# A change to a kernel

A Trainium2 kernel in raw Bass. Each change is traced through the code before it is run; then its result is given, and at the end why.

## The inputs

From the reference program:

~~~python
D_MODEL = 1024
BATCH = 1
SEQ = 128
DEPTH = 1
DEC_BATCH = 1
DEC_SEQ = 256
PAST_LEN = 128
GRID_W = 64
N_HEADS = 16
QK_NOPE_DIM = 64
QK_ROPE_DIM = 32
V_DIM = 64
Q_LORA = 384
KV_LORA = 256
ROPE_BASE = 10000.0
Q_BLOCK = 128
ATTN_SCALE = 1.0 / math.sqrt(QK_NOPE_DIM + QK_ROPE_DIM)
CONV_C = D_MODEL
CONV_K = 31
CONV_PAD = CONV_K // 2
N_EXPERTS = 64
TOP_K = 8
N_GROUPS = 8
TOPK_GROUPS = 4
EXPERT_FF = 256
ROUTED_SCALE = 2.5
EPS = 1e-6
N_MOD = 6
IN_COLS = Q_LORA + KV_LORA + QK_ROPE_DIM + 2 * CONV_C + 2 * D_MODEL
SPLITS = [Q_LORA, Q_LORA + KV_LORA, Q_LORA + KV_LORA + QK_ROPE_DIM,
          Q_LORA + KV_LORA + QK_ROPE_DIM + 2 * CONV_C]
kernel_name = "hybrid_mla_conformer_moe_dit_step"
_drawn_inputs = setup_inputs
def setup_inputs(seed: int = 0) -> dict:
    key = jax.random.key(seed)
    ks = iter(jax.random.split(key, 40))
    def nrm(shape, scale=1.0):
        return jax.random.normal(next(ks), shape, jnp.float32) * scale
    def gain(shape):
        return 1.0 + 0.05 * jax.random.normal(next(ks), shape, jnp.float32)
    L, D = DEPTH, D_MODEL
    return {
        'x_prompt': nrm((BATCH, SEQ, D)),
        'x_sample': nrm((DEC_BATCH, DEC_SEQ, D)),
        'cache_ckv': nrm((DEC_BATCH, L, PAST_LEN, KV_LORA)),
        'cache_krope': nrm((DEC_BATCH, L, PAST_LEN, QK_ROPE_DIM)),
        'c': nrm((DEC_BATCH, D)),
        'c_ctx': nrm((D,)),
        'mod_w': nrm((L, D, N_MOD * D), 0.5 * D ** -0.5),
        'mod_b': nrm((L, N_MOD * D), 0.02),
        'norm1_g': gain((L, D)),
        'w_in': nrm((L, D, IN_COLS), D ** -0.5),
        'q_norm_g': gain((L, Q_LORA)),
        'w_uq': nrm((L, Q_LORA, N_HEADS * (QK_NOPE_DIM + QK_ROPE_DIM)), Q_LORA ** -0.5),
        'kv_norm_g': gain((L, KV_LORA)),
        'w_ukv': nrm((L, KV_LORA, N_HEADS * (QK_NOPE_DIM + V_DIM)), KV_LORA ** -0.5),
        'w_o_attn': nrm((L, N_HEADS * V_DIM, D), (N_HEADS * V_DIM) ** -0.5),
        'conv_w': nrm((L, CONV_K, CONV_C), CONV_K ** -0.5),
        'conv_b': nrm((L, CONV_C), 0.02),
        'conv_ln_g': gain((L, CONV_C)),
        'conv_ln_b': nrm((L, CONV_C), 0.02),
        'w_pw2': nrm((L, CONV_C, D), CONV_C ** -0.5),
        'w_out': nrm((L, D, D), D ** -0.5),
        'norm2_g': gain((L, D)),
        'router_w': nrm((L, D, N_EXPERTS), D ** -0.5),
        'router_bias': nrm((L, N_EXPERTS), 0.01),
        'exp_w_gate': nrm((L, N_EXPERTS, D, EXPERT_FF), D ** -0.5),
        'exp_w_up': nrm((L, N_EXPERTS, D, EXPERT_FF), D ** -0.5),
        'exp_w_down': nrm((L, N_EXPERTS, EXPERT_FF, D), EXPERT_FF ** -0.5),
        'sh_w_gate': nrm((L, D, EXPERT_FF), D ** -0.5),
        'sh_w_up': nrm((L, D, EXPERT_FF), D ** -0.5),
        'sh_w_down': nrm((L, EXPERT_FF, D), EXPERT_FF ** -0.5),
        'final_g': gain((D,)),
    }
def setup_inputs(seed=0):
    import zlib
    import numpy as np
    out = dict(_drawn_inputs(seed))
    spreads = {}
    factors = {'cache_ckv': 3.012,
     'cache_krope': 4.772,
     'q_norm_g': 8.0,
     'conv_b': 4.098,
     'conv_ln_g': 2.872,
     'conv_ln_b': 4.268}
    for name, (base, spread) in spreads.items():
        noise = np.random.default_rng([zlib.crc32(name.encode()), seed]).standard_normal(out[name].shape)
        drawn = base * np.exp(spread * noise) if base else spread * noise
        out[name] = __import__('jax').numpy.asarray(drawn.astype(out[name].dtype))
    for name, factor in factors.items():
        out[name] = (out[name] * factor).astype(out[name].dtype)
    return out
~~~

## The kernel

This version passes the check below. Parts that the changes do not touch are left out, as marked.

~~~python
from contextlib import ExitStack
import concourse.bass as bass
from concourse import mybir
F32 = mybir.dt.float32
F32R = mybir.dt.float32r
I32 = mybir.dt.int32
ALU = mybir.AluOpType
ACT = mybir.ActivationFunctionType
AX = mybir.AxisListType.X
P = 128
D = 1024
KD = D // P
NT = 3
T = NT * P
# ... lines 15 to 19 left out
LATW = QL + KVL + RD
CK = 31
PAD = CK // 2
CW = 400
ZW = CW + CK - 1
NE, FF, TOPK, NG = 64, 256, 8, 8
EPS = 1e-6
ROUNDS = T // P
NJ = ROUNDS * NE
BIG = float(1 << 20)
IW = 2048
NRAW, NHL = 4, 3
UNROLL = 8
NO_TOKEN = 4096
TAIL_SUMS = 4 * NT + 4
def constants():
    import numpy as np
    i = np.arange(P)
    parts = {"ident": np.eye(P), "before": (i[:, None] < i[None, :]), "ones": np.ones((P, P)),
             "slot": np.broadcast_to((i % 8 * 16 + i // 8)[None, :], (P, P))}
    pos = np.arange(2 * P)
    inv = (np.float32(10000.0) ** (-np.arange(8, dtype=np.float32) / np.float32(8))).astype(np.float32)
    ang = np.stack([(pos // 64).astype(np.float32)[:, None] * inv,
                    (pos % 64).astype(np.float32)[:, None] * inv], axis=1).reshape(2, P, 16)
    parts["cos"] = np.cos(ang).transpose(1, 0, 2).reshape(P, 32)
    parts["sin"] = np.sin(ang).transpose(1, 0, 2).reshape(P, 32)
    parts["token"] = i[:, None] + P * np.arange(NT)[None, :]
    at, n = {}, 0
    for k, v in parts.items():
        at[k] = (n, n + v.shape[1])
        n += v.shape[1]
    return np.concatenate([np.asarray(v, np.float32) for v in parts.values()], axis=1), at
def front_items():
    it = [("mod", 0, k) for k in range(KD)]
    it += [("lat", b, h) for b in range(2) for h in range(2)]
    it += [("conv", j) for j in range(KD)]
    it += [("gate", j) for j in range(KD)]
    it += [("uq", b) for b in range(3)]
    it += [("uk",), ("uv",)]
    it += [("mod", s, k) for s in (1, 2) for k in range(KD)]
    it += [("wo", j) for j in range(4)]
    it += [("pw2", j) for j in range(4)]
# ... lines 62 to 68 stand in the diff
        g += [("ca", j), ("cg", j)]
        if j == 1:
            g += [("qnT", c) for c in range(3)] + [("ckT", c) for c in range(2)]
    g += [("gl", j) for j in range(16)]
    g += [("uq", b, t) for b in range(3) for t in range(NT)]
    g += [("krT",)]
    g += [("uk", i) for i in range(8)]
    g += [("uv", kt, b) for kt in range(4) for b in range(2)]
    g += [("qT", h) for h in range(H)]
    front = g
    g = []
    for h in range(H + 3):
        if h < H and h % KD == 0:
            g += [("mod", 1 + h // KD)]
        if h < H:
            g += [("s", h, t) for t in range(NT)]
        if h >= 4 and h % 2 == 0:
            g += [("pv", (h - 4) // 2)]
        if 2 <= h < H + 2:
            g += [("pT", h - 2, 0), ("pT", h - 2, 1)]
    attention = g
    g = []
    g += [("wo", 0), ("wo", 1), ("mean",), ("wo", 2), ("wo", 3), ("var",)]
    g += [("wo", j) for j in range(4, KD)]
    g += [("pw2", j) for j in range(KD)]
    g += [("wout", b, t) for b in range(2) for t in range(NT)]
    g += [("h2T", 0, 0), ("h2T", 0, 1), ("h2T", 1, 0), ("rt", 0), ("h2T", 1, 1), ("rt", 1), ("rt", 2), ("shgu", 0)]
    g += [("h2T", 2, 0), ("shgu", 1), ("h2T", 2, 1), ("pos",), ("shgu", 2), ("list", 0), ("total",), ("shT", 0)]
    g += [("list", 1), ("shT", 1), ("shT", 2)]
    return front, attention, g
def psum_use():
    use, of_bank = {}, [[] for _ in range(8)]
    def take(g, b):
        if g is not None:
            use[g] = (b, len(of_bank[b]))
            of_bank[b].append(g)
    front, attention, back = psum_groups()
    for i, g in enumerate(front):
        take(g, i % 8)
    held = len(front) % 8
    others, at = [(held + 1 + i) % 8 for i in range(7)], 0
    for g in attention:
        if g[0] == "mod":
# ... lines 112 to 125 left out
def hybrid_step(nc, x_prompt, x_sample, cache_ckv, cache_krope, c, c_ctx, mod_w, mod_b, norm1_g, w_in,
# ... lines 127 to 131 left out
    item_no = {n: i for i, n in enumerate(items)}
    NI = len(items)
    cuts = [i for i, n in enumerate(items) if n[0] != "mod"]
# ... lines 135 to 137 left out
    with ExitStack() as ctx:
# ... lines 139 to 141 left out
        def sem(name):
            return ctx.enter_context(nc.semaphore(name))
# ... lines 144 to 153 left out
        vt = sb("vt", [P, 64], A + 3.625)
        cwt = sb("cwt", [P, KD * CK], A + 3.875)
# ... lines 156 to 168 left out
        hTh = sb("hTh", [P, KD, T], A + 41, F32R)
        hTl = sb("hTl", [P, KD, T], A + 53, F32R)
        lat = sb("lat", [P, NT + 1, LATW], A + 65)
        sgc = sb("sgc", [P, 2, T], A + 75.5)
        sgs = sb("sgs", [P, 2, T], A + 78.5)
        ftmp = sb("ftmp", [P, 2, T], A + 81.5)
        qnh = sb("qnh", [P, 3, T], A + 84.5, F32R)
        qnl = sb("qnl", [P, 3, T], A + 89, F32R)
        modr1 = sb("modr1", [P, 512], A + 109)
# ... lines 178 to 180 left out
        cwrow = sb("cwrow", [4 * CK, 2 * P], A + 121.5)
# ... lines 182 to 253 left out
        hdl = [sb(f"hdl{i}", [P, FF], R + 14 + i, F32R) for i in range(2)]
        acc = sb("acc", [P, NT, D], 0)
        tb = {1: [(0, 1, sb("row1a", [P, 1, D], 12)), (1, 3, sb("row1b", [P, 2, D], 24))],
              2: [(0, 2, sb("row2a", [P, 2, D], A + 97)), (2, 3, sb("row2b", [P, 1, D], A + 25))],
              3: [(0, 2, sb("row3a", [P, 2, D], 48)), (2, 3, sb("row3b", [P, 1, D], 72))],
              4: [(0, 3, sb("row4", [P, NT, D], A + 41))]}
        shd = sb("shd", [P, 2, D], 16)
        tx = sb("tx", [P, NT, D], A + 77)
        tg = sb("tg", [P, 2, D], A + 57)
        g2s = sb("g2s", [1, 2, D], R)
        fgr = sb("fgr", [P, D], A + 105)
        tout = sb("tout", [P, NT, D], A + 109)
        ys_last = [sb(f"ys_last{i}", [P, D], A + 109 + 8 * i) for i in range(2)]
        tjunk = sb("tjunk", [P, D], A + 121)
        sig_d = dram("sig_d", [16, P, T])
        h2_d = dram("h2_d", [T, D])
        x1_d = dram("x1_d", [P, NT, D])
        mod_d = dram("mod_d", [2, 4 * D])
        y_d = dram("y_d", [T * TOPK, D])
        def conv_slot(k):
            return (0, KD + 1)[k] if k < 2 else k - 1
        def conv_out(k):
            return zb[:, conv_slot(k), 0:CW]
        def swished(k):
            return zh[:, conv_slot(k), 0:T]
        def cst_of(name, rows=P):
            a, b = at[name]
            return con[0:rows, a:b]
        ident, before, ones, slot = (cst_of(n) for n in ("ident", "before", "ones", "slot"))
        cosv = cst_of("cos").rearrange("p (t a f) -> p t a f", t=2, a=2)
        sinv = cst_of("sin").rearrange("p (t a f) -> p t a f", t=2, a=2)
        token = cst_of("token")
        V_G1, V_CB, V_LG, V_LB, V_QG, V_MB, V_END = 0, 8, 16, 24, 32, 35, 51
        small_in = sem("small_in")
        rows_in, con_in, cw_in = sem("rows_in"), sem("con_in"), sem("cw_in")
        c_in, silc_done = sem("c_in"), sem("silc_done")
        x_in = sem("x_in")
        raw_in = [sem(f"raw_in{i}") for i in range(4)]
        mraw_in = [sem(f"mod_raw_in{i}") for i in range(4)]
        hi_done, lo_done, half_used = sem("hi_done"), sem("lo_done"), sem("half_used")
        filled = [sem(f"bank_filled{i}") for i in range(8)]
        act_seq, dve_seq, pool_seq = sem("act_seq"), sem("dve_seq"), sem("pool_seq")
# ... lines 296 to 302 stand in the diff
        cks_out = sem("cks_out")
        zeros_done, sgc_done, z_done, conv_step = (sem(n) for n in ("zeros_done", "sgc_done", "z_done", "conv_step"))
        sgs_done, sgs_out = sem("sgs_done"), [sem(f"sgs_out{i}") for i in range(2)]
        qtok_done, qrope_done, qT_act, qT_dve = (sem(n) for n in ("qtok_done", "qrope_done", "qT_act", "qT_dve"))
        kT_done, v_done = sem("kT_done"), sem("v_done")
        nmax_done, exp_done, prn_done = sem("nmax_done"), sem("exp_done"), sem("prn_done")
        pTa_done, pTv_done, pv_out = sem("pTa_done"), sem("pTv_done"), sem("pv_out")
        mod_done = sem("mod_done")
        ahi_done, alo_done = sem("ahi_done"), sem("alo_done")
        siga_in, sigc_in = sem("siga_in"), sem("sigc_in")
        cen_done, sq_done, lnv_done, lns_done, zn_done, zf_done, znh_done, znl_done = (
            sem(n) for n in ("cen_done", "sq_done", "lnv_done", "lns_done", "zn_done", "zf_done", "znh_done", "znl_done"))
        m_done, mh_done, ml_done = sem("m_done"), sem("mh_done"), sem("ml_done")
        xr_in, g2row_in = sem("xr_in"), sem("g2row_in")
        mod_rows_out, g1_in, a2_in, b2_in = (sem(n) for n in ("mod_rows_out", "g1_in", "a2_in", "b2_in"))
        x1_done, h2_done = sem("x1_done"), sem("h2_done")
        x1_out = sem("x1_out")
        h2d_out = sem("h2d_out")
        h2g_done, h2T_done = sem("h2g_done"), sem("h2T_done")
        wr_in, shw_in = sem("wr_in"), [sem(f"shw_in{h}") for h in range(2)]
        rsc_done, mask_done, rtab_done = sem("rsc_done"), sem("mask_done"), sem("rtab_done")
        shs_done, shh_done, shT_done, shd_in, sh_filled = (
            sem(n) for n in ("shs_done", "shh_done", "shT_done", "shd_in", "sh_filled"))
        xraw_in = [sem(f"expert_raw_in{i}") for i in range(6)]
        ghi_done, glo_done, dhi_done, dlo_done = (
            sem(n) for n in ("ghi_done", "glo_done", "dhi_done", "dlo_done"))
        oh_done, list_filled, list_done = sem("oh_done"), sem("list_filled"), sem("list_done")
        gathered = [sem(f"gathered{i}") for i in range(2)]
        xt_filled, xgh_done, xgl_done = sem("xt_filled"), sem("xgh_done"), sem("xgl_done")
        gu_filled, sg_done, hd_done = sem("gu_filled"), sem("sg_done"), sem("hd_done")
        ht_filled, hdh_done, hdl_done = sem("ht_filled"), sem("hdh_done"), sem("hdl_done")
        dn_filled, ys_done = sem("dn_filled"), sem("ys_done")
        scattered = [sem(f"scattered{i}") for i in range(2)]
        row_in = {n: sem(f"row{n}_in") for n in range(5)}
        late_in = {n: [sem(f"row{n}{part}_in") for part in "ab"] for n in (5, 6, 7)}
        tail_in = sem("tail_in")
        sum_done, y_done = (sem(n) for n in ("sum_done", "y_done"))
        g2s_in, g2_filled, g2_done = sem("g2s_in"), sem("g2_filled"), sem("g2_done")
        scattered_last = [sem(f"scattered_last{i}") for i in range(2)]
        y_out = sem("y_out")
        def link(eng, key, ins):
# ... lines 344 to 347 left out
        def got(eng, g):
            b, n = use[g]
            eng.wait_ge(filled[b], n + 1)
            return psum[b]
        def read_by(g):
            k = g[0]
            n = g[1] if len(g) > 1 else 0
            return {
                "ct": lambda: (silc_done, 1), "vt": lambda: (vt_done, 1), "cw": lambda: (vt_done, 2), "mod": lambda: (mod_done, n + 1),
                "modc": lambda: (ab1_done, 4), "hT": lambda: (f_done, n + 1),
                "lat": lambda: (lat_done, NT * n + g[2] + 1),
                "ca": lambda: (z_done, n + 1), "cg": lambda: (sgc_done, n + 1),
                "qnT": lambda: (f_done, KD + n + 1), "ckT": lambda: (flo_done, KD + 3 + n + 1),
# ... lines 361 to 372 left out
        halves = [n for n in items if n[0] in ("lat", "wout") and n[-1] == 0]
        def wait_used(eng, i):
# ... lines 375 to 379 left out
            if kind in ("lat", "uq", "wout"):
# ... lines 381 to 427 left out
        def item_shape(n):
            return {"mod": (4, 512), "lat": (4, 336), "conv": (8, 256), "gate": (8, 256), "uq": (3, 512),
# ... lines 430 to 435 left out
        def hl(n):
            i = place(item_no[n])
# ... lines 438 to 444 left out
        def _(sp):
            def src_of(n):
                kind = n[0]
                if kind == "lat":
# ... lines 449 to 460 left out
            def load(i):
                n = items[i]
                tile, landed, _ = raw_of(i)
                if i >= 8:
                    held = i - NRAW if i >= 12 else i - 8
                    if items[held][0] == "mod":
                        _, s, k = items[held]
                        if k == KD - 1:
                            got(sp, ("mod", s))
# ... lines 470 to 477 left out
                elif n[0] == "mod":
# ... lines 479 to 500 left out
            sp.dma_start(lat[:, 3, QL:QL + KVL], cache_ckv[0, 0]).then_inc(small_in, 16)
# ... lines 502 to 614 left out
        def _(pool):
            pool.memset(zb[:, :, :], 0.0).then_inc(zeros_done, 1)
            pool.wait_ge(latn_done, 2 * NT)
            pool.dma_start(new_ckv[0, 0], lat[:, 0, QL:QL + KVL]).then_inc(cks_out, 16)
            pool.dma_start(new_krope[0, 0], lat[:, 0, QL + KVL:LATW]).then_inc(cks_out, 16)
# ... lines 620 to 678 left out
                gather(0, k)
            in_order(pool, step)
            for cc in range(2):
                pool.dma_start(g2s[:, cc, :], mod_row(5, cc)).then_inc(g2s_in, 16)
        @block.scalar
        def _(act):
            def split(i):
                if i not in cut_no:
                    return
                n = items[i]
                tile, landed, count = raw_of(i)
                act.wait_ge(landed, count)
                if cut_no[i] >= NHL:
                    wait_used(act, cuts[cut_no[i] - NHL])
                k, w = item_shape(n)
                act.activation(hi[place(i)][:, 0:k * w], tile[:, 0:k * w], ACT.Copy).then_inc(hi_done, 1)
            ident_a, ident_b = at["ident"]
            act.dma_start(con[:, ident_a:ident_b], consts[:, ident_a:ident_b]).then_inc(c_in, 16)
            act.dma_start(crow[0:8, :], c[0].rearrange("(a b) -> a b", b=P)).then_inc(c_in, 16)
            act.dma_start(crow[8:16, :], c_ctx.rearrange("(a b) -> a b", b=P)).then_inc(c_in, 16)
            act.dma_start(con[:, ident_b:CN], consts[:, ident_b:CN]).then_inc(con_in, 16)
            for src, r in ((norm1_g, V_G1), (conv_b, V_CB), (conv_ln_g, V_LG), (conv_ln_b, V_LB),
                           (q_norm_g, V_QG)):
                n = src.shape[-1] // P
                act.dma_start(vrow[r:r + n, :], src[0].rearrange("(a b) -> a b", b=P)).then_inc(rows_in, 16)
            act.dma_start(vrow[V_MB:V_END, :], mod_b[0, 0:2048].rearrange("(a b) -> a b", b=P)).then_inc(rows_in, 16)
            act.dma_start(cwrow[:, :], conv_w[0].rearrange("k (q n) -> (k q) n", q=4)).then_inc(cw_in, 16)
            p = got(act, ("ct",))
            act.activation(silc[:, :].rearrange("p (a k c) -> p a k c", a=3, c=2),
                           p[:, 0:16].rearrange("p (c k) -> p k c", c=2).unsqueeze(1).to_broadcast([P, 3, KD, 2]),
                           ACT.Silu).then_inc(silc_done, 1)
            def mod_rows(s, dst):
                p = got(act, ("mod", s))
                act.activation(dst, p[:, :], ACT.Copy).then_inc(mod_done, 1)
            act.wait_ge(x_in, 32)
            for t in range(NT):
                if t:
                    act.wait_ge(ssq_done, t)
                act.activation(junk[:, :], x[:, t, :], ACT.Square,
                               accum_out=stat[:, t:t + 1]).then_inc(ssq_done, 1)
            act.wait_ge(rms_v, 1)
# ... lines 720 to 734 stand in the diff
                for t in range(NT):
                    p = got(act, ("lat", b, t))
                    act.activation(lat[:, t, 336 * b:336 * b + 336], p[:, 0:336], ACT.Copy).then_inc(lat_done, 1)
            act.wait_ge(lat_done, 2 * NT)
            for t in range(NT):
                act.activation(junk[:, 0:QL], lat[:, t, 0:QL], ACT.Square, accum_out=stat[:, 16 + t:17 + t]).then_inc(ssq_done, 1)
                act.wait_ge(ssq_done, NT + 2 * t + 1)
                act.activation(junk[:, 0:KVL], lat[:, t, QL:QL + KVL], ACT.Square, accum_out=stat[:, 19 + t:20 + t]).then_inc(ssq_done, 1)
                act.wait_ge(ssq_done, NT + 2 * t + 2)
            act.wait_ge(rms_v, 2)
            act.activation(stat[:, 32:38], stat[:, 24:30], ACT.Sqrt).then_inc(rms_a, 1)
            for j in range(KD):
                split(item_no[("conv", j)] + 2)
                p = got(act, ("cg", j))
                if j >= 2:
                    act.wait_ge(z_done, j - 1)
                act.activation(sgc[:, j % 2, :], p[:, 0:T], ACT.Sigmoid).then_inc(sgc_done, 1)
                if j == 1:
                    for k in range(3):
                        act.wait_ge(f_done, KD + k + 1)
                        act.activation(qnh[:, k, :], ftmp[:, k % 2, :], ACT.Copy).then_inc(fhi_done, 1)
                    for k in range(2):
                        p = got(act, ("ckT", k))
                        act.activation(ckh[:, k, :], p[:, :], ACT.Copy).then_inc(fhi_done, 1)
            def spill_gate(j):
                act.wait_ge(sgs_done, j + 1)
                act.dma_start(sig_d[j], sgs[:, j % 2, :]).then_inc(sgs_out[j % 2], 16)
            for j in range(16):
                if j % 2 == 0:
                    split(item_no[("gate", j // 2)] + 2)
                p = got(act, ("gl", j))
                if j >= 2:
                    act.wait_ge(sgs_out[j % 2], 16 * (j // 2))
                act.activation(sgs[:, j % 2, :], p[:, 0:T], ACT.Sigmoid).then_inc(sgs_done, 1)
                if j:
                    spill_gate(j - 1)
            spill_gate(15)
            for b in range(3):
                split(item_no[("uq", b)] + 2)
                for t in range(NT):
                    p = got(act, ("uq", b, t))
                    act.activation(qtok[:, t, 512 * b:512 * b + 512], p[:, :], ACT.Copy).then_inc(qtok_done, 1)
            split(item_no[("uk",)] + 2)
# ... lines 778 to 782 left out
            act.activation(kT[ND:HD, 0, :], p[0:RD, :], ACT.Copy).then_inc(krT_done, 1)
            for i in range(8):
                p = got(act, ("uk", i))
                act.activation(kT[0:ND, 2 * i, :], p[0:ND, :], ACT.Copy).then_inc(kT_done, 1)
                act.activation(kT[0:ND, 2 * i + 1, :], p[ND:P, :], ACT.Copy).then_inc(kT_done, 1)
            split(item_no[("uv",)] + 2)
            for kt in range(4):
                for b in range(2):
                    p = got(act, ("uv", kt, b))
                    act.activation(V[:, kt, 512 * b:512 * b + 512], p[:, :], ACT.Copy).then_inc(v_done, 1)
            for h in range(0, H, 2):
                p = got(act, ("qT", h))
                act.activation(qT[:, h, :], p[0:HD, 0:T], ACT.Copy, scale=-SCALE).then_inc(qT_act, 1)
# ... lines 796 to 805 left out
            def value_hi(chunks):
                for k in chunks:
                    act.wait_ge(pv_out, k + 1)
                    act.activation(aTh[:, k, :], aT[:, k, :], ACT.Copy).then_inc(ahi_done, 1)
            for h in range(H + 4):
                if h == H - 2:
                    split(item_no[("wo", 0)])
                if h in (KD - 1, H - 1):
                    mod_rows(1 + h // KD, modr2[:, 512 * (h // KD):512 * (h // KD) + 512])
                if h < H:
                    exps(h)
                if h >= 4 and h % 2 == 0:
                    i = (h - 4) // 2
                    p = got(act, ("pv", i))
                    act.activation(aT[:, i, :], p[:, 0:T], ACT.Copy).then_inc(pv_out, 1)
                if 2 <= h < H + 2:
# ... lines 822 to 824 left out
                    act.activation(pT[(h - 2) % 4][:, 0:512], p[:, :], ACT.Copy).then_inc(pTv_done, 1)
                    p = got(act, ("pT", h - 2, 1))
                    act.activation(pT[(h - 2) % 4][:, 512:896], p[:, 0:384], ACT.Copy).then_inc(pTa_done, 1)
                if H - 1 <= h <= H:
                    split(item_no[("wo", h - H + 2)])
                value_hi({13: (0, 1, 2), 14: (3, 4), 15: (5,), 16: (6,)}.get(h, ()))
            value_hi((KD - 1,))
            split(item_no[("wo", 3)])
            for k in range(KD):
                act.wait_ge(cen_done, k + 1)
                if k >= 2:
                    act.wait_ge(var_step, k - 1)
                act.activation(sq[:, k % 2, :], conv_out(k), ACT.Square).then_inc(sq_done, 1)
            split(item_no[("pw2", 0)])
# ... lines 839 to 842 left out
            for k in range(KD):
# ... lines 844 to 846 left out
                for a, b, o in ((0, P, 0), (P + PAD, P + PAD + 2 * P, P)):
                    act.activation(zf[:, k % 2, o:o + b - a], conv_out(k)[:, a:b], ACT.Silu,
                                   scale=vt[:, V_LG + k:V_LG + k + 1], bias=vt[:, V_LB + k:V_LB + k + 1]).then_inc(zf_done, 1)
                act.wait_ge(zf_done, 2 * k + 2)
                act.activation(swished(k), zf[:, k % 2, :], ACT.Copy).then_inc(znh_done, 1)
                if k == 3:
                    split(item_no[("pw2", 1)])
            for j in range(4):
                split(item_no[("pw2", j)] + 2)
                for k in (2 * j, 2 * j + 1):
                    act.wait_ge(m_done, KD + k + 1)
                    act.activation(mh[:, k, :], m[:, k, :], ACT.Copy).then_inc(mh_done, 1)
            for b in range(2):
                split(item_no[("wout", b, 0)] + 2)
                split(item_no[("wout", b, 1)] + 2)
# ... lines 862 to 869 left out
            def turned2(t):
                for b in range(2):
                    p = got(act, ("h2T", t, b))
                    act.activation(h2T[:, 4 * b:4 * b + 4, P * t:P * t + P],
                                   p[:, :].rearrange("p (k n) -> p k n", k=4), ACT.Copy).then_inc(h2T_done, 1)
            def regrouped2(t):
                act.wait_ge(h2_done, t + 1)
                act.activation(h2g[:, t, :].rearrange("p (c q) -> p q c", c=KD),
                               h2p[:, t, :].rearrange("p (q c) -> p q c", c=KD), ACT.Copy).then_inc(h2g_done, 1)
# ... lines 879 to 884 left out
            def shared_turned(t):
                p = got(act, ("shT", t))
                act.activation(shT[t][:, :], p[:, 0:FF], ACT.Copy).then_inc(shT_done, 1)
            def gate_up_hi(i, k, w):
# ... lines 889 to 893 left out
                act.activation(hgu[k % 2][:, :, w, :], src, ACT.Copy).then_inc(ghi_done, 1)
            def down_hi(i, k, last=False):
# ... lines 896 to 901 left out
                act.activation(hi[down_place(k, last)][:, :], raw[s][:, :], ACT.Copy).then_inc(dhi_done, 1)
            def turn_hi(i, k):
# ... lines 904 to 907 left out
                for b in range(2):
                    act.activation(xgh[k % 2][:, 4 * b:4 * b + 4, :],
                                   psum[2 + b][:, :].rearrange("p (k n) -> p k n", k=4), ACT.Copy).then_inc(xgh_done, 1)
# ... lines 911 to 916 left out
            def hidden_hi(i, k):
# ... lines 918 to 921 left out
                act.activation(hdh[k % 2][:, :], psum[4][:, 0:FF], ACT.Copy).then_inc(hdh_done, 1)
            def rows_out(i, k, last=False):
# ... lines 924 to 929 left out
                act.activation(to[:, 0:512], low[:, :], ACT.Copy)
                act.activation(to[:, 512:D], high[:, :], ACT.Copy).then_inc(ys_done, 1)
# ... lines 932 to 982 left out
            for cc in range(2):
                act.wait_ge(g2_filled, cc + 1)
                for b in range(2):
                    ins = act.activation(tg[:, cc, 512 * b:512 * b + 512], psum[6 + b][:, :], ACT.Copy)
# ... lines 987 to 989 left out
                if t:
                    act.wait_ge(ssq_done, 4 * NT + t)
                act.activation(tjunk[:, :], acc[:, t, :], ACT.Square, accum_out=stat[:, 16 + t:17 + t]).then_inc(ssq_done, 1)
                act.wait_ge(rms_v, t + 3)
                act.activation(stat[:, 60 + t:61 + t], stat[:, 57 + t:58 + t], ACT.Sqrt).then_inc(rms_a, 1)
        @block.vector
        def _(dve):
            def split(i):
                if i not in cut_no:
                    return
                n = items[i]
                dve.wait_ge(hi_done, cut_no[i] + 1)
                k, w = item_shape(n)
                tile, _, _ = raw_of(i)
                dve.tensor_tensor(lo[place(i)][:, 0:k * w], tile[:, 0:k * w],
                                  hi[place(i)][:, 0:k * w].bitcast(F32), ALU.subtract).then_inc(lo_done, 1)
            dve.wait_ge(ssq_done, NT)
            dve.tensor_scalar(stat[:, 4:7], stat[:, 0:3], 1.0 / D, EPS, ALU.mult, ALU.add).then_inc(rms_v, 1)
            dve.wait_ge(rms_a, 1)
            dve.reciprocal(stat[:, 12:15], stat[:, 8:11]).then_inc(rstd_done, 1)
            dve.wait_ge(rstd_done, 1)
            for t in range(NT):
                dve.tensor_scalar(xn[:, t, :], x[:, t, :], stat[:, 12 + t:13 + t], None, ALU.mult).then_inc(xn_done, 1)
            p = got(dve, ("modc",))
            pv = p[:, :].rearrange("p (k b r) -> p b k r", k=4, b=4)
            abv = ab1[:, :].rearrange("p (v c k) -> p v c k", v=2, c=2)
            dve.wait_ge(vt_done, 1)
            for v in (1, 0):
                for cc in range(2):
                    dve.tensor_tensor(abv[:, 1 - v, cc, :].rearrange("p (b k) -> p b k", b=2), pv[:, 2 * v:2 * v + 2, :, 1 - cc],
                                      vt[:, V_MB + 8 * v:V_MB + 8 * v + 8].rearrange("p (b k) -> p b k", b=2),
                                      ALU.add).then_inc(ab1_done, 1)
            dve.wait_ge(ab1_done, 4)
            for cc in range(2):
                dve.scalar_tensor_tensor(out=abv[:, 0, cc, :], in0=abv[:, 0, cc, :], scalar=1.0,
                                         in1=vt[:, V_G1:V_G1 + 8], op0=ALU.add, op1=ALU.mult).then_inc(ab1_done, 1)
            dve.wait_ge(ab1_done, 6)
            for k in range(KD):
                p = got(dve, ("hT", k))
                if k >= 2:
                    dve.wait_ge(flo_done, k - 1)
                for cc, a, b in ((0, 0, TC), (1, TC, T)):
# ... lines 1032 to 1044 stand in the diff
            for b in range(2):
                split(item_no[("lat", b, 0)] + 2)
                split(item_no[("lat", b, 1)] + 2)
            dve.wait_ge(small_in, 64)
            dve.wait_ge(ssq_done, 3 * NT)
            link(dve, "v", dve.tensor_scalar(stat[:, 24:27], stat[:, 16:19], 1.0 / QL, EPS, ALU.mult, ALU.add))
            dve.tensor_scalar(stat[:, 27:30], stat[:, 19:22], 1.0 / KVL, EPS, ALU.mult, ALU.add).then_inc(rms_v, 1)
            dve.wait_ge(rms_a, 2)
            dve.reciprocal(stat[:, 32:38], stat[:, 32:38]).then_inc(rstd_done, 1)
            dve.wait_ge(rstd_done, 2)
            for t in range(NT):
                dve.tensor_scalar(lat[:, t, 0:QL], lat[:, t, 0:QL], stat[:, 32 + t:33 + t], None, ALU.mult).then_inc(latn_done, 1)
                dve.scalar_tensor_tensor(out=lat[:, t, QL:QL + KVL], in0=lat[:, t, QL:QL + KVL],
                                         scalar=stat[:, 35 + t:36 + t], in1=gkv[:, :],
                                         op0=ALU.mult, op1=ALU.mult).then_inc(latn_done, 1)
            def rope(dst, src, tt, nh):
                cs = cosv[:, tt].unsqueeze(1).to_broadcast([P, nh, 2, 8])
                sn = sinv[:, tt].unsqueeze(1).to_broadcast([P, nh, 2, 8])
                w = nh * 16
                v = [rp[:, q, 0:w].rearrange("p (h a f) -> p h a f", h=nh, a=2) for q in range(4)]
                a, b = src[:, :, :, 0, :], src[:, :, :, 1, :]
                for q, (s, tr) in enumerate(((a, cs), (b, sn), (a, sn), (b, cs))):
                    ins = dve.tensor_tensor(v[q], s, tr, ALU.mult)
                    if q == 3:
                        link(dve, "v", ins)
                dve.tensor_tensor(dst[:, :, :, 0, :], v[0], v[1], ALU.subtract)
                link(dve, "v", dve.tensor_tensor(dst[:, :, :, 1, :], v[2], v[3], ALU.add))
            def head_view(ap, nh):
                return ap.rearrange("p (h a b f) -> p h a b f", h=nh, a=2, b=2)
            for t in (1, 2):
                rope(head_view(kr[:, t * RD:(t + 1) * RD], 1), head_view(lat[:, t, QL + KVL:LATW], 1), t - 1, 1)
            dve.tensor_copy(kr[:, 0:RD], lat[:, 0, QL + KVL:LATW]).then_inc(kr_done, 1)
            taps = [(2 * q + n % 2, n // 2) for q in range(KD // 2) for n in range(2 * CK)]
            tap_no = {}
            def conv_tap(j, k):
                src, dst = zb[:, j + 1, k:k + CW], conv_out(j)
                wk = cwt[:, CK * j + k:CK * j + k + 1]
                if k == 0:
                    dve.wait_ge(z_done, j + 1)
                    if j >= 2:
                        dve.wait_ge(conv_step, tap_no[j - 2, CK - 1])
                        dve.wait_ge(conv_step, tap_no[j - j % 2 - 1, CK - 1])
                    ins = dve.tensor_scalar(dst, src, wk, vt[:, V_CB + j:V_CB + j + 1], ALU.mult, ALU.add)
# ... lines 1088 to 1093 left out
            def conv_some(n):
                for _ in range(n):
                    for at, (j, k) in enumerate(taps[0:2 * CK]):
# ... lines 1097 to 1100 left out
            for j in range(KD):
                split(item_no[("conv", j)] + 2)
# ... lines 1103 to 1109 left out
                if j == 1:
                    for k in range(3):
                        p = got(dve, ("qnT", k))
                        dve.wait_ge(flo_done, KD + k - 1)
                        dve.tensor_scalar(ftmp[:, k % 2, :], p[:, 0:T], vt[:, V_QG + k:V_QG + k + 1], None,
                                          ALU.mult).then_inc(f_done, 1)
                        dve.wait_ge(fhi_done, KD + k + 1)
                        dve.tensor_tensor(qnl[:, k, :], ftmp[:, k % 2, :], qnh[:, k, :].bitcast(F32),
                                          ALU.subtract).then_inc(flo_done, 1)
                    for k in range(2):
                        p = got(dve, ("ckT", k))
                        dve.wait_ge(fhi_done, KD + 3 + k + 1)
# ... lines 1122 to 1124 left out
            for j in range(8):
                split(item_no[("gate", j)] + 2)
# ... lines 1127 to 1132 left out
            for b in range(3):
                split(item_no[("uq", b)] + 2)
# ... lines 1135 to 1142 left out
            split(item_no[("uk",)] + 2)
# ... lines 1144 to 1147 left out
            split(item_no[("uv",)] + 2)
# ... lines 1149 to 1153 left out
            for h in range(H + 1):
# ... lines 1155 to 1172 left out
                if h == H - 2:
                    split(item_no[("wo", 0)])
# ... lines 1175 to 1177 left out
            for h in (H - 1, H):
                split(item_no[("wo", h - H + 2)])
# ... lines 1180 to 1190 left out
            split(item_no[("wo", 3)])
            p = got(dve, ("mean",))
            dve.wait_ge(conv_step, KD * CK)
# ... lines 1194 to 1198 left out
            split(item_no[("pw2", 0)])
# ... lines 1200 to 1203 left out
            for k in range(KD):
# ... lines 1205 to 1209 left out
                if k == 4:
                    split(item_no[("pw2", 1)])
# ... lines 1212 to 1217 left out
            for j in range(4):
                split(item_no[("pw2", j)] + 2)
# ... lines 1220 to 1254 left out
            split(item_no[("wout", 1, 0)])
            split(item_no[("wout", 1, 1)])
# ... lines 1257 to 1497 left out
        def _(pe):
            order = iter(matmul_order())
            def begin(g):
                assert next(order) == g, g
                b, n = use[g]
                if n:
                    pe.wait_ge(*read_by(of_bank[b][n - 1]))
                return psum[b]
            def end(g, ins):
                ins.then_inc(filled[use[g][0]], 1)
            def mm3(out, ah, al, bh, bl, first, last):
                pe.matmul(out, ah, bh, start=first, stop=False)
                pe.matmul(out, ah, bl, start=False, stop=False)
                return pe.matmul(out, al, bh, start=False, stop=last)
            def item(n):
                pe.wait_ge(lo_done, cut_no[item_no[n]] + 1)
                return hl(n)
            def turn(out, src):
                n = src.shape[0]
                return pe.transpose(out, src, ident[0:n, 0:n])
            def mod_item(p, s, k):
                i = item_no[("mod", s, k)]
                tile, landed, count = raw_of(i)
                pe.wait_ge(landed, count)
                for j in range(4):
                    ins = pe.matmul(p[32 * j:32 * j + 32, :], silc[:, 2 * k:2 * k + 32], tile[:, 512 * j:512 * j + 512],
                                    start=(k == 0), stop=(k == KD - 1))
                if k == KD - 1:
                    end(("mod", s), ins)
                else:
                    ins.then_inc(mod_used, 1)
            pe.wait_ge(c_in, 16 * 3)
            p = begin(("ct",))
            end(("ct",), turn(p[:, 0:16], crow[:, :]))
            def turn_hidden_rows(k):
                p = begin(("hT", k))
                for t in range(NT):
                    ins = turn(p[:, P * t:P * t + P], xn[:, t, P * k:P * k + P])
                end(("hT", k), ins)
            pe.wait_ge(silc_done, 1)
            pmod = begin(("mod", 0))
            mod_item(pmod, 0, 0)
# ... lines 1540 to 1557 stand in the diff
            for k in range(4):
                ins = turn(p[:, P * k:P * k + P], modr1[:, P * k:P * k + P])
            end(("modc",), ins)
            first = [begin(("lat", 0, 0)), begin(("lat", 0, 1))]
            turn_hidden_rows(3)
            first.append(begin(("lat", 0, 2)))
            for b in range(2):
                ps = [begin(("lat", b, t)) for t in range(NT)] if b else first
                for h in range(2):
                    wh, wl = item(("lat", b, h))
                    for k in range(4):
                        kk = 4 * h + k
                        if b == 0:
                            pe.wait_ge(flo_done, kk + 1)
                        for t in range(NT):
                            ins = mm3(ps[t][:, 0:336], hTh[:, kk, P * t:P * t + P], hTl[:, kk, P * t:P * t + P],
                                      wh[:, k, :], wl[:, k, :], kk == 0, kk == 7)
                            if kk == 7:
                                end(("lat", b, t), ins)
                        if b == 0 and kk < 4:
                            turn_hidden_rows(kk + 4)
                    if not h:
                        ins.then_inc(half_used, 1)
            def by_channel(g, wh, wl, col, ah, al, ready=None):
                p = begin(g)
                for k in range(KD):
                    if ready is not None:
                        pe.wait_ge(ready, k + 1)
                    ins = mm3(p[:, 0:T], wh[:, k, col:col + P], wl[:, k, col:col + P], ah(k) if callable(ah) else ah[:, k, :], al[:, k, :],
                              k == 0, k == KD - 1)
                end(g, ins)
            for j in range(KD):
                wh, wl = item(("conv", j))
                by_channel(("ca", j), wh, wl, 0, hTh, hTl)
                by_channel(("cg", j), wh, wl, P, hTh, hTl)
                if j == 1:
                    pe.wait_ge(latn_done, 2 * NT)
                    for k in range(3):
                        p = begin(("qnT", k))
                        for t in range(NT):
                            ins = turn(p[:, P * t:P * t + P], lat[:, t, P * k:P * k + P])
                        end(("qnT", k), ins)
                    pe.wait_ge(small_in, 64)
                    for k in range(2):
                        p = begin(("ckT", k))
                        for t in range(4):
                            ins = turn(p[:, P * t:P * t + P], lat[:, t, QL + P * k:QL + P * k + P])
                        end(("ckT", k), ins)
            for j in range(KD):
                wh, wl = item(("gate", j))
                for b in range(2):
                    by_channel(("gl", 2 * j + b), wh, wl, P * b, hTh, hTl)
# ... lines 1610 to 1649 left out
            for h in range(H + 3):
                if h < H:
                    if h % KD == 0:
                        pmod = begin(("mod", 1 + h // KD))
                    mod_item(pmod, 1 + h // KD, h % KD)
# ... lines 1655 to 1693 left out
            for j in range(4):
# ... lines 1695 to 1697 left out
                if j == 0:
                    pe.wait_ge(conv_step, KD * CK)
# ... lines 1700 to 1703 left out
                if j == 1:
                    p = begin(("var",))
                    for k in range(KD):
                        pe.wait_ge(sq_done, k + 1)
                        ins = pe.matmul(p[:, 0:CW], ones, sq[:, k % 2, :], start=(k == 0), stop=(k == KD - 1))
                        if k < KD - 1:
                            ins.then_inc(var_step, 1)
# ... lines 1711 to 1961 left out
~~~

## The check

Each version is built for the chip and then run in the instruction-level simulator with its race detector on. The run must end, and the outputs must be finite and agree with the reference within bounds. A version can fail by a data race, a semaphore race, a deadlock, NaN or inf, wrong values, a read of memory that it has not written, or a refusal by the build. The simulator fills memory that was never written with NaN and refuses most reads of bytes that still belong to an earlier tile.

## Change 1, to the kernel above

~~~diff
--- before.py
+++ after.py
@@ -62,7 +62,7 @@
     it += [("wout", b, h) for b in range(2) for h in range(2)]
     return it
 def psum_groups():
-    g = [("ct",), ("mod", 0), ("vt",), ("cw",), None, ("hT", 0), None, ("hT", 1), ("hT", 2), None, ("modc",)]
+    g = [("ct",), ("mod", 0), ("vt",), None, None, ("hT", 0), None, ("hT", 1), ("hT", 2), ("cw",), ("modc",)]
     g += [("lat", 0, 0), ("lat", 0, 1), ("hT", 3), ("lat", 0, 2)]
     g += [("hT", c) for c in range(4, KD)] + [("lat", 1, t) for t in range(NT)]
     for j in range(KD):
@@ -296,7 +296,7 @@
         seq = {"a": 0, "v": 0, "p": 0}
         vt_done, mod_used = sem("vt_done"), sem("mod_used")
         ssq_done, rms_v, rms_a, rstd_done, xn_done = (sem(n) for n in ("ssq_done", "rms_v", "rms_a", "rstd_done", "xn_done"))
-        ab1_done, pos_done, var_step, pv_half = sem("ab1_done"), sem("pos_done"), sem("var_step"), sem("pv_half")
+        ab1_done, pos_done, var_step = sem("ab1_done"), sem("pos_done"), sem("var_step")
         f_done, fhi_done, flo_done = sem("f_done"), sem("fhi_done"), sem("flo_done")
         lat_done, latn_done = sem("lat_done"), sem("latn_done")
         kr_done, krT_done, krep_done = sem("kr_done"), sem("krT_done"), sem("krep_done")
@@ -720,15 +720,17 @@
             act.activation(stat[:, 8:11], stat[:, 4:7], ACT.Sqrt).then_inc(rms_a, 1)
             p = got(act, ("vt",))
             act.activation(vt[:, 0:V_END], p[:, 0:V_END], ACT.Copy).then_inc(vt_done, 1)
-            p = got(act, ("cw",))
-            act.activation(cwt[:, :].rearrange("p (q a k) -> p a k q", q=4, a=2),
-                           p[:, 0:KD * CK].rearrange("p (a k q) -> p a k q", a=2, q=4), ACT.Copy).then_inc(vt_done, 1)
             mod_rows(0, modr1[:, :])
             split(item_no[("lat", 0, 0)])
-            split(item_no[("lat", 0, 1)])
             for c8 in range(KD):
                 act.wait_ge(f_done, c8 + 1)
                 act.activation(hTh[:, c8, :], ftmp[:, c8 % 2, :], ACT.Copy).then_inc(fhi_done, 1)
+                if c8 == 1:
+                    split(item_no[("lat", 0, 1)])
+                if c8 == 2:
+                    p = got(act, ("cw",))
+                    act.activation(cwt[:, :].rearrange("p (q a k) -> p a k q", q=4, a=2),
+                                   p[:, 0:KD * CK].rearrange("p (a k q) -> p a k q", a=2, q=4), ACT.Copy).then_inc(vt_done, 1)
             for b in range(2):
                 split(item_no[("lat", b, 0)] + 2)
                 split(item_no[("lat", b, 1)] + 2)
@@ -1032,13 +1034,14 @@
                     ins = dve.tensor_scalar(ftmp[:, k % 2, a:b], p[:, a:b], abv[:, 0, cc, k:k + 1],
                                             abv[:, 1, cc, k:k + 1], ALU.mult, ALU.add)
                 ins.then_inc(f_done, 1)
-                if k == 1:
+                if k == 0:
                     split(item_no[("lat", 0, 0)])
+                if k == 3:
+                    split(item_no[("lat", 0, 1)])
                 if k:
                     dve.wait_ge(fhi_done, k)
                     dve.tensor_tensor(hTl[:, k - 1, :], ftmp[:, (k - 1) % 2, :], hTh[:, k - 1, :].bitcast(F32),
                                       ALU.subtract).then_inc(flo_done, 1)
-            split(item_no[("lat", 0, 1)])
             dve.wait_ge(fhi_done, KD)
             dve.tensor_tensor(hTl[:, KD - 1, :], ftmp[:, (KD - 1) % 2, :], hTh[:, KD - 1, :].bitcast(F32),
                               ALU.subtract).then_inc(flo_done, 1)
@@ -1540,18 +1543,18 @@
             pe.wait_ge(rows_in, 16 * 6)
             p = begin(("vt",))
             end(("vt",), turn(p[:, 0:V_END], vrow[0:V_END, :]))
+            for k in range(1, 5):
+                mod_item(pmod, 0, k)
+            pe.wait_ge(xn_done, NT)
+            for k in range(3):
+                turn_hidden_rows(k)
+            for k in range(5, KD):
+                mod_item(pmod, 0, k)
             pe.wait_ge(cw_in, 16)
             p = begin(("cw",))
             for a in range(2):
                 ins = turn(p[:, 4 * CK * a:4 * CK * a + 4 * CK], cwrow[:, P * a:P * a + P])
             end(("cw",), ins)
-            for k in range(1, 6):
-                mod_item(pmod, 0, k)
-            pe.wait_ge(xn_done, NT)
-            for k in range(3):
-                turn_hidden_rows(k)
-            for k in range(6, KD):
-                mod_item(pmod, 0, k)
             pe.wait_ge(con_in, 16)
             pe.wait_ge(mod_done, 1)
             p = begin(("modc",))
~~~

### Trace

1. Hunks in order.
 - `psum_groups`: `("cw",)` leaves list index 3 for index 9, which were the slots of a `None`.
 - Semaphores: `pv_half` is no longer created.
 - Scalar: the `cwt` copy (`vt_done` 2) moves from before `mod_rows(0, ...)` to after `c8 == 2`. `split(lat 0 1)` moves to after `c8 == 1`.
 - Vector: `split(lat 0 0)` moves from k==1 to k==0, and `split(lat 0 1)` moves from after the loop to k==3.
 - Tensor: the `cw` transposes move to after mod item 7, and the hidden turns 0 to 2 now follow mod item 4 instead of 5.

2. Banks. The old head has 11 entries and so does the new one, so every later group keeps its index and `len(front) % 8` is unchanged. The new head is ct 0, mod0 1, vt 2, None 3, None 4, hT0 5, None 6, hT1 7, hT2 at index 8 (bank 0), cw at 9 (bank 1), modc at 10 (bank 2). Then come lat00 bank 3, lat01 bank 4, hT3 bank 5, lat02 bank 6, hT4 bank 7, hT5 bank 0, hT6 bank 1, hT7 bank 2, lat(1,0) bank 3. Bank 1 becomes mod0, cw, hT6. Bank 3 starts with lat00, which has n=0 and so needs no wait.

3. Does the tensor queue meet `assert next(order) == g`? The issue order is ct, mod0, vt, hT0, hT1, hT2, cw, modc, lat00, lat01, hT3, lat02. The list without `None` reads the same. The body of `matmul_order` is left out; both lists contain `None`, so its handling of `None` is not new.

4. Could cw overwrite mod0 in bank 1 before it is read? `begin(("cw",))` has n=1, so it waits on `read_by(("mod", 0))`, which is `(mod_done, 1)`. That increment sits on the ScalarE copy into `modr1`, which itself waits for `filled[1] >= 1`, set by the last matmul of mod item 7. The read has therefore finished. The Trainium skill (PSUM) warns that two engines in one bank and quadrant at once collide; here the semaphore separates them. Both cw transposes write columns 0:124 and 124:248, under one 2 KiB bank.

5. Does hT6 overwrite cw? `begin(("hT", 6))` has n=2 and waits for `(vt_done, 2)`. The cw copy is the second `vt_done` increment on the same in-order queue, after the vt copy. `filled[1]` counts mod0 1, cw 2, hT6 3, matching `got` with n+1 in each case. modc in bank 2 waits for `(vt_done, 1)`, which only the vt copy can meet first. No other printed instruction increments `vt_done`.

6. Mod items and hidden turns. Item 0 is issued before vt, then 1 to 4, the turns, and 5 to 7. The open mod accumulation is in bank 1, while the turns write banks 5, 7 and 0. No `start` there clears bits of bank 1. hT2 in bank 0 follows ct and waits for `silc_done` 1, which PE has already waited for. `mod_used` still rises once per item 0 to 6, in order. The loads at i=8 to 11 are held on items 0 to 3, all issued before the `xn_done` wait. Items 5 to 7 belong to the first eight loads, which take no holder wait.

7. Does a cycle form around the new cw place? PE reaches cw after item 7 and waits for `cw_in` 16 and `mod_done` 1. ScalarE reaches `mod_rows` after the rms chain and vt, needing DVE only for `rms_v` 1. DVE makes `xn` from `rms_a` 1 without PE. So cw, then modc, complete. DVE then forms `ab1` (`vt_done` 1) and enters the loop.

8. First trips.
 - ScalarE: split lat00 gives `hi_done` 1 before any `f_done` wait.
 - DVE k=0: `f_done` 1, then split lat00 waits for `hi_done` 1 and gives `lo_done` 1. No cycle there.
 - k=1: `f_done` 2, waits for `fhi_done` 1, gives `flo_done` 1.
 - ScalarE c8=1: `fhi_done` 2, then split lat01 gives `hi_done` 2.
 - k=2: waits for `flo_done` 1, gives `f_done` 3, waits for `fhi_done` 2, gives `flo_done` 2.
 - ScalarE c8=2: `fhi_done` 3, then `got(cw)`, `filled[1] >= 2`. PE passed cw before modc, and DVE could not have given `f_done` 1 without modc, so this wait is already met.

9. Middle trips. k=3 needs hT3, which PE issues after modc with bank 5 released by `f_done` 1. It gives `f_done` 4, then split lat01 waits for `hi_done` 2, which depends only on c8=1 and the landed load for item 9. `lo_done` becomes 2, then `flo_done` 3. k=4 needs hT4, which PE turns at kk=0 after `lo_done` 1 and `flo_done` 1. hT5 needs `flo_done` 2; hT6 needs `flo_done` 3 and `vt_done` 2; hT7 needs `flo_done` 4, given in trip k=4. None of these depends on a later trip. PE's second half waits for `lo_done` 2, now given earlier than the loop's end.

10. Last trips and the split numbering. k=7 follows hT7 and waits for `fhi_done` 7; the tail waits for `fhi_done` 8. The cuts are lat00 0, lat01 1, lat10 2, lat11 3. ScalarE raises `hi_done` in the order 0, 1, then 2, 3 through the `+ 2` calls, and DVE uses the same order, so no wait counts the wrong item. Cut numbers 0 and 1 are below `NHL` = 3 and take no `wait_used`.

11. Is `ftmp` reused too early? At k, DVE waits for `flo_done` k-1. The subtraction that gives it waited for `fhi_done` k-1, so ScalarE has read slot (k-2)%2. The splits neither touch `ftmp` nor remove a wait.

12. Does a tap read `cwt` before the moved write? DVE gets hT6 by `filled[1] >= 3`, and PE issued hT6 only after `vt_done` 2. The taps follow the loop on DVE. That chain closes the access without any reliance on the old order.

13. Does a writer reach `cwrow` (A+121.5) before the later transposes read it? Removed from before ScalarE's split lat00 was `got(cw)`, so `hi[1]` may now be written while PE reads `cwrow`. The declarations of `hi` and `lo` are left out. Printed early buffers (`lat`, `sgc`, `ftmp`, `hTh`, `modr1`) lie below A+111. `tjunk` does overlap but comes at the tail. The exact base of `hi` cannot be checked here, and the printed lines show no overlap. `cwrow` is still filled under `cw_in` 16, and `ident` under `c_in` 48, before the read.

14. `pv_half`: no printed line uses it; the scalar pv copies use `pv_out`. Uses in left-out lines cannot be excluded, though nothing printed suggests one.

15. Weighing. The riskiest new access is cw in bank 1 between mod0 and hT6, closed by `pe.wait_ge(*read_by(of_bank[b][n - 1]))` with `(mod_done, 1)` and `(vt_done, 2)`. The earlier splits close on `hi_done` 1 and 2 without a cycle. No fault follows from the printed lines; what remains is the unseen placement of `hi` and an unseen use of `pv_half`. The forecast is that the version will pass.

Verdict before the run: it passes the check (chance of passing: 90 in 100).

### Result

The version passed the check.

## Why change 1 passed

A near version deadlocked:

~~~text
DeadlockException: Deadlock detected!
simulate(): machine quiescent with 39 timeline(s) still parked — deadlock:
  core 0 I-1237: parked on SemWait { wait: SyncWait { sync_type: semaphore, id: 140, ant_name: Some("f_done"), wait_mode: sem_ge_imm, wait_value: Some(7), wait_reg: None }, receive_overhead_ns: 8 }
  core 0 I-234: parked on SemWait { wait: SyncWait { sync_type: semaphore, id: 116, ant_name: Some("lo_done"), wait_mode: sem_ge_imm, wait_value: Some(3), wait_reg: None }, receive_overhead_ns: 0 }
[cut]
~~~

From that version to this one:

~~~diff
--- before.py
+++ after.py
@@ -297,5 +297,5 @@
         vt_done, mod_used = sem("vt_done"), sem("mod_used")
         ssq_done, rms_v, rms_a, rstd_done, xn_done = (sem(n) for n in ("ssq_done", "rms_v", "rms_a", "rstd_done", "xn_done"))
-        ab1_done, pos_done, var_step, pv_half = sem("ab1_done"), sem("pos_done"), sem("var_step"), sem("pv_half")
+        ab1_done, pos_done, var_step = sem("ab1_done"), sem("pos_done"), sem("var_step")
         f_done, fhi_done, flo_done = sem("f_done"), sem("fhi_done"), sem("flo_done")
         lat_done, latn_done = sem("lat_done"), sem("latn_done")
@@ -728,7 +728,8 @@
                 if c8 == 1:
                     split(item_no[("lat", 0, 1)])
-            p = got(act, ("cw",))
-            act.activation(cwt[:, :].rearrange("p (q a k) -> p a k q", q=4, a=2),
-                           p[:, 0:KD * CK].rearrange("p (a k q) -> p a k q", a=2, q=4), ACT.Copy).then_inc(vt_done, 1)
+                if c8 == 2:
+                    p = got(act, ("cw",))
+                    act.activation(cwt[:, :].rearrange("p (q a k) -> p a k q", q=4, a=2),
+                                   p[:, 0:KD * CK].rearrange("p (a k q) -> p a k q", a=2, q=4), ACT.Copy).then_inc(vt_done, 1)
             for b in range(2):
                 split(item_no[("lat", b, 0)] + 2)
~~~

The fragile place is bank 1, now used by `("mod", 0)`, then `("cw",)`, then `("hT", 6)`. Before turning `("hT", 6)`, PE's `begin` runs `pe.wait_ge(*read_by(of_bank[b][n - 1]))`, which is `(vt_done, 2)`. Only ScalarE's `cwt` copy supplies that second increment.

The passing version issues the copy under `if c8 == 2`, after needing only `f_done` 3. `("cw",)` comes before `("modc",)` on PE, and DVE needs `("modc",)` before any `f_done`, so `got(act, ("cw",))` cannot hold the loop up.

The near version issued the copy after the whole `c8` loop, so it needed `f_done` 8. The cycle is:
- PE waits for `vt_done` 2 before `("hT", 6)`.
- DVE at k=6 waits for that group and cannot give `f_done` 7.
- ScalarE at c8=6 waits for `f_done` 7 and never reaches the copy.

The parked `f_done` wait with value 7 is likely that ScalarE wait. The `lo_done` 3 wait is a consequence, since cut 2 is split only after the loops. Its queue is not named; the wait is likely a buffer-reuse wait in the left-out lines, because PE would be parked earlier.

The deciding rule is in the code: a bank's next group waits for its previous reader, and each queue takes its waits in order.

The trace in hindsight. The forecast was right. Steps 5, 8 and 9 decided it: `("hT", 6)` needs `vt_done` 2, the copy comes at c8=2, and no wait depends on a later trip. Recounted, `("hT", 6)` is list index 17, bank 1, and `flo_done` 3 precedes its turn.

Step 1 is false in "which were the slots of a `None`": old index 3 held `("cw",)`, and only index 9 was `None`.

Step 13 rested on the unseen base of `hi` and step 14 on unseen uses of `pv_half`. The pass shows that the simulator met no overlap race with `cwrow` and the build no missing name. It settles nothing about the chip. Step 3 left `matmul_order` unseen; the pass settles that its order assertion held.

To carry over. When a PSUM group moves to another bank in a rotation, find the next group in that bank and check that the moved group's reader is issued before its engine waits on anything that next group must produce.
